# A change to a kernel

A Trainium2 kernel in raw Bass. Each change is traced through the code before it is run; then its result is given, and at the end why.

## The inputs

From the reference program:

~~~python
D_MODEL = 1024
BATCH = 1
SEQ = 512
DEPTH = 2
HEAD_DIM = 64
A_HEADS = 8
A_KV_HEADS = 2
B_HEADS = 8
B_KV_HEADS = 2
IDX_HEADS = 8
IDX_DIM = 64
WINDOW = 128
BLOCK = 128
TOPK_MAX = 256
ROPE_THETA = 10000.0
D_FF = ((-(-8 * D_MODEL // 3)) + 255) // 256 * 256
ALPHA = (2.0 * DEPTH) ** 0.25
BETA = (8.0 * DEPTH) ** -0.25
A_Q = A_HEADS * HEAD_DIM
A_KV = A_KV_HEADS * HEAD_DIM
B_Q = B_HEADS * HEAD_DIM
B_KV = B_KV_HEADS * HEAD_DIM
I_Q = IDX_HEADS * IDX_DIM
I_K = IDX_DIM
I_W = IDX_HEADS
_PIECES = [A_Q, A_KV, A_KV, B_Q, B_KV, B_KV, I_Q, I_K]
SPLITS = [int(v) for v in np.cumsum(_PIECES)]
D_IN = SPLITS[-1] + I_W
kernel_name = "hybrid_swa_sink_dsa_deepnorm_adaln"
_drawn_inputs = setup_inputs
def setup_inputs(seed: int = 0) -> dict:
    key = jax.random.key(seed)
    ks = jax.random.split(key, 20)
    f32 = jnp.float32
    nrm = lambda k, shape, s: jax.random.normal(k, shape, f32) * s
    x = nrm(ks[0], (BATCH, SEQ, D_MODEL), 1.0)
    c = nrm(ks[1], (BATCH, D_MODEL), 1.0)
    offset = jax.random.randint(ks[2], (BATCH, 1), 0, 1024, dtype=jnp.int32)
    positions = offset + jnp.arange(SEQ, dtype=jnp.int32)[None, :]
    w_ada = nrm(ks[3], (DEPTH, D_MODEL, 6 * D_MODEL), 0.5 * D_MODEL ** -0.5)
    b_ada = nrm(ks[4], (DEPTH, 6 * D_MODEL), 0.01)
    col_scale = np.ones((D_IN,), np.float32)
    col_scale[SPLITS[1]:SPLITS[2]] = BETA
    col_scale[SPLITS[4]:SPLITS[5]] = BETA
    w_in = nrm(ks[5], (DEPTH, D_MODEL, D_IN), D_MODEL ** -0.5) * jnp.asarray(col_scale)
    attn_sinks = nrm(ks[6], (DEPTH, A_HEADS), 1.0)
    g_a = 1.0 + nrm(ks[7], (DEPTH, A_Q), 0.02)
    g_b = 1.0 + nrm(ks[8], (DEPTH, B_Q), 0.02)
    w_o = nrm(ks[9], (DEPTH, A_Q + B_Q, D_MODEL), BETA * (A_Q + B_Q) ** -0.5)
    ln1_g = 1.0 + nrm(ks[10], (DEPTH, D_MODEL), 0.02)
    ln1_b = nrm(ks[11], (DEPTH, D_MODEL), 0.02)
    w_gate = nrm(ks[12], (DEPTH, D_MODEL, D_FF), D_MODEL ** -0.5)
    w_up = nrm(ks[13], (DEPTH, D_MODEL, D_FF), D_MODEL ** -0.5)
    w_down = nrm(ks[14], (DEPTH, D_FF, D_MODEL), BETA * D_FF ** -0.5)
    ln2_g = 1.0 + nrm(ks[15], (DEPTH, D_MODEL), 0.02)
    ln2_b = nrm(ks[16], (DEPTH, D_MODEL), 0.02)
    return {"x": x, "c": c, "positions": positions, "w_ada": w_ada, "b_ada": b_ada,
            "w_in": w_in, "attn_sinks": attn_sinks, "g_a": g_a, "g_b": g_b, "w_o": w_o,
            "ln1_g": ln1_g, "ln1_b": ln1_b, "w_gate": w_gate, "w_up": w_up, "w_down": w_down,
            "ln2_g": ln2_g, "ln2_b": ln2_b}
def setup_inputs(seed=0):
    import zlib
    import numpy as np
    out = dict(_drawn_inputs(seed))
    spreads = {}
    factors = {'attn_sinks': 4.013, 'g_a': 6.032, 'g_b': 5.72}
    for name, (base, spread) in spreads.items():
        noise = np.random.default_rng([zlib.crc32(name.encode()), seed]).standard_normal(out[name].shape)
        drawn = base * np.exp(spread * noise) if base else spread * noise
        out[name] = __import__('jax').numpy.asarray(drawn.astype(out[name].dtype))
    for name, factor in factors.items():
        out[name] = (out[name] * factor).astype(out[name].dtype)
    return out
~~~

## The kernel

This version passes the check below. Parts that the changes do not touch are left out, as marked.

~~~python
from contextlib import ExitStack
import numpy as np
import concourse.bass as bass
from concourse import mybir
F32 = mybir.dt.float32
F32R = mybir.dt.float32r
I32 = mybir.dt.int32
ALU = mybir.AluOpType
ACT = mybir.ActivationFunctionType
P = 128
D_MODEL, SEQ, DEPTH = 1024, 512, 2
HD = 64
HEADS = 8
# ... lines 14 to 20 left out
T = SEQ // P
KD = D_MODEL // P
# ... lines 23 to 28 left out
CP = tuple(KD // k for k in CK)
C0P = tuple(sum(CP[:c]) for c in range(5))
# ... lines 31 to 34 left out
RING = 4
# ... lines 36 to 40 left out
BANKS = {0: 0, 1: 4, 2: 0, 3: 0, WO0: 0, WO1: 4, DN00: 0, DN01: 4, DN10: 4, DN11: 0}
# ... lines 42 to 48 left out
QB_BANK = 5
# ... lines 50 to 59 left out
ASIDE_FROM = 3 * KD + 4
# ... lines 61 to 82 left out
def build_trunk(nc, x, c_col, positions, inv_freq, weights, w_ada, b_ada, b_gate, ln_col, ln_row, sinks, g_col, out):
    with ExitStack() as ctx:
        def sb(name, shape, dt=F32, on=ctx):
            return on.enter_context(nc.sbuf_tensor(name, shape, dt))
        def sem(name):
            return ctx.enter_context(nc.semaphore(name))
        bank = [ctx.enter_context(nc.psum_tensor(f"bank{i}", [P, 512], F32)) for i in range(8)]
# ... lines 90 to 96 left out
        ada_w = sb("ada_w", [P, RING, PW])
# ... lines 98 to 104 left out
        cos_t = sb("cos_t", [P, T, HD])
        sin_t = sb("sin_t", [P, T, HD])
# ... lines 107 to 112 left out
        nsink = sb("nsink", [P, DEPTH, HEADS])
# ... lines 114 to 126 left out
        with ExitStack() as att:
            pq = sb("pq", [P, 2, T, 512], on=att)
            pk = sb("pk", [P, T, 256], on=att)
            v_b = sb("v_b", [P, T, P + HD], on=att)
            v_a = sb("v_a", [P, T, P + HD], on=att)
# ... lines 132 to 139 left out
        angles = pq[:, 1, 0:2]
# ... lines 141 to 154 left out
        raw_in = [sem(f"raw_in{i}") for i in range(RING)]
        ada_first_in = [sem(f"ada_first_in{i}") for i in range(2 * KD)]
# ... lines 157 to 162 stand in the diff
        out_done = sem("out_done")
        consts = sem("consts")
# ... lines 165 to 173 left out
        h_hi = sem("h_hi")
        h_lo = sem("h_lo")
        proj_evac = sem("proj_evac")
# ... lines 177 to 179 left out
        roped = sem("roped")
# ... lines 181 to 183 left out
        rotated = sem("rotated")
# ... lines 185 to 212 left out
        ada_used = sem("ada_used")
# ... lines 214 to 217 left out
        mod_reduced = sem("mod_reduced")
# ... lines 219 to 238 left out
        def wait_phase(eng, l, q, t):
            if place(q, t) < T - 1:
                eng.wait_ge(tile_done, l * 33 + 3 * q + place(q, t) + 1)
            else:
                eng.wait_ge(piece_used, used(l, PHASES[q][0] + PHASES[q][1] - 1))
# ... lines 244 to 249 left out
        def parts_free(eng, stage, t):
            back = 2 if stage == 0 else 1
            if stage > 0 or t >= back:
                eng.wait_ge(h_hi, at_tile(stage, t) - back)
                eng.wait_ge(h_lo, at_tile(stage, t) - back)
        def at_tile(stage, t):
# ... lines 256 to 261 stand in the diff
            return 64 * l + 8 * u + h + 1
        def at_unit(l, u):
# ... lines 264 to 289 left out
        def rope_views(c, t):
            heads = (8, 4, 8, 2, 8)[c]
            v = pk[:, t, 0:heads * HD] if c in (1, 3) else pq[:, (c // 2) % 2, t, :]
# ... lines 293 to 306 stand in the diff
        block = ctx.enter_context(nc.Block())
        @block.sync
# ... lines 309 to 334 left out
        def _(pool):
            fetched = [2 * KD]
            def ada_fetch(upto):
                while fetched[0] < upto:
                    n = fetched[0]
                    pool.wait_ge(ada_used, n - RING + 1)
                    if n < 2 * KD + RING:
                        pool.wait_ge(mod_reduced, 2)
                    pool.dma_start(ada_w[:, n % RING, :], w_ada[n // KD, n % KD]).then_inc(ada_in[n % RING], 16)
                    fetched[0] += 1
            def rsqrt(l, r):
                n = rs_index(l, r)
                pool.wait_ge(rs_asked, n + 1)
# ... lines 348 to 354 stand in the diff
                    pool.wait_ge(roped, at_roped(l, c, t) - 1)
                rotate(nc.gpsimd, c, t).then_inc(rotated, 1)
                pool.wait_ge(rotated, at_roped(l, c, t))
                rotate_sum(nc.gpsimd, c, t).then_inc(roped, 1)
            def gain(l, j):
                p = l * NP + WO_P + j
                pool.wait_ge(raw_in[p % RING], 16 * (p // RING + 1))
                for cols, g in gained(p):
                    m = nc.gpsimd.tensor_scalar(w_raw[:, p % RING, cols], w_raw[:, p % RING, cols], g, None, ALU.mult)
# ... lines 364 to 370 left out
            def affine(stage, t):
                pool.wait_ge(row_in, 32 * stage)
                pool.wait_ge(x_transposed, at_tile(stage, t))
                for half in range(2):
                    cols = slice(half * HALF, (half + 1) * HALF)
                    m = nc.gpsimd.tensor_tensor(xs[:, t, cols], xs[:, t, cols], g_row[:, cols], ALU.mult)
# ... lines 377 to 382 left out
            def ln_rows(stage):
                if stage > 1:
                    pool.wait_ge(affine_done, at_tile(stage - 2, T - 1))
                pool.dma_start(g_row[:], ln_row[stage - 1, 0:1, :].to_broadcast([P, D_MODEL])).then_inc(row_in, 16)
                pool.dma_start(b_row[:], ln_row[stage - 1, 1:2, :].to_broadcast([P, D_MODEL])).then_inc(row_in, 16)
# ... lines 388 to 407 left out
                    summed += 1
            for l in range(DEPTH):
# ... lines 410 to 429 stand in the diff
                    if i in ROPE_AT:
                        rope(l, 4, ROPE_AT.index(i))
                    if i == ROPE_AT[-1]:
                        pool.wait_ge(roped, at_roped(l, 4, T - 1))
                        pool.dma_start(scratch[:], b_gate[2 * l].to_broadcast([P, D_MODEL])).then_inc(gate_in[0], 16)
# ... lines 435 to 445 left out
                if l == 0:
# ... lines 447 to 453 left out
                    ada_fetch(6 * DEPTH * KD)
# ... lines 455 to 458 left out
        def _(pe):
# ... lines 460 to 467 left out
            def transpose_x(stage, t, b0):
# ... lines 469 to 471 left out
                else:
                    pe.wait_ge(xhat_ready, at_tile(stage - 1, t))
                if t >= 2:
                    pe.wait_ge(h_scaled_dve, scaled_dve(stage, t - 2))
                    pe.wait_ge(h_scaled_act, at_tile(stage, t - 2))
# ... lines 477 to 510 left out
            def accumulate(l, q, j0, j1, a_hi, a_lo, nk, width, wait_tile, wait_rows=None):
                p0, n = PHASES[q]
                for j in range(j0, j1):
# ... lines 514 to 517 left out
                    for t in range(T):
# ... lines 519 to 521 left out
                        for kk in range(nk):
                            k = j * nk + kk
                            cols = slice(kk * width, (kk + 1) * width)
                            m = split_product(bank[BANKS[q] + t][:, 0:width], a_hi[:, k, rows], a_lo[:, k, rows],
# ... lines 526 to 529 left out
                        elif j == n - 1:
                            m.then_inc(tile_done, 1)
            def finish_tile(l, q, t, a_hi, a_lo, wait_tile):
# ... lines 533 to 536 left out
                for j in range(n - 4, n):
# ... lines 538 to 540 left out
                    for kk in range(2):
                        k = 2 * j + kk
                        cols = slice(kk * 512, (kk + 1) * 512)
                        m = split_product(bank[BANKS[q] + t][:], a_hi[:, k, rows], a_lo[:, k, rows],
# ... lines 545 to 549 left out
            def project_first(l):
                p0, n = PHASES[0]
                def block(t, j):
# ... lines 553 to 555 left out
                    if j == 0:
                        pe.wait_ge(h_lo, at_tile(2 * l, t))
# ... lines 558 to 560 left out
                    for kk in range(CK[0]):
                        k = j * CK[0] + kk
                        cols = slice(kk * CW[0], (kk + 1) * CW[0])
                        m = split_product(bank[BANKS[0] + t][:], hT_hi[:, k, rows], hT_lo[:, k, rows],
# ... lines 565 to 567 left out
                    elif j == n - 1:
# ... lines 569 to 583 left out
            def project(l, c, j0, j1):
                def wait_tile(t):
                    if c == 1:
# ... lines 587 to 593 stand in the diff
                rows = slice(t * P, (t + 1) * P)
                for j in range(2, n):
# ... lines 596 to 598 left out
                    for kk in range(CK[2]):
                        k = j * CK[2] + kk
                        cols = slice(kk * CW[2], (kk + 1) * CW[2])
                        m = split_product(bank[BANKS[2] + t][:], hT_hi[:, k, rows], hT_lo[:, k, rows],
# ... lines 603 to 607 left out
            def project_keys(l, j, tiles):
                p = PHASES[3][0] + j
                s = slot(l, p)
                for t in tiles:
# ... lines 612 to 618 stand in the diff
                        cols = slice(kk * CW[3], (kk + 1) * CW[3])
                        m = split_product(bank[BANKS[3] + t][:, 0:CW[3]], hT_hi[:, k, rows], hT_lo[:, k, rows],
# ... lines 621 to 623 left out
                    elif j == CP[3] - 1:
                        m.then_inc(tile_done, 1)
            def wait_bank2(l, before):
                kind, n = before
                if kind == "y":
                    pe.wait_ge(yT_hi, at_unit(l, n))
                    pe.wait_ge(yT_lo, at_unit(l, n))
# ... lines 631 to 643 stand in the diff
                        pe.wait_ge(qk_ready, at_chunk(l, 2, 0))
                else:
# ... lines 646 to 650 left out
            def transpose_keys(l, c, t):
                pe.wait_ge(roped_dve, at_roped(l, c, t))
                if t == 0:
# ... lines 654 to 660 stand in the diff
            def index_scores(l, i, h0, h1):
                t = IDX_TILES[i]
                for h in range(h0, h1):
                    n = 24 * l + 8 * i + h
                    if i == 0 and h < 3:
                        pe.wait_ge(qk_ready, at_chunk(l, 1, 0))
                    elif i == 0 and h == 3:
                        pe.wait_ge(qk_ready, at_chunk(l, 1, T - 1))
# ... lines 669 to 671 left out
                    pe.matmul(index_bank(h)[:, 0:(t + 1) * P], qT[g:g + HD, 0, h // 2, t * P:(t + 1) * P],
                              kiT[g:g + HD, 0:(t + 1) * P], start=True, stop=True).then_inc(idx_scored, 1)
            def head_scores(l, u, h):
                kind, t = UNITS[u]
                lo, hi = keys_of(UNITS[u])
# ... lines 677 to 687 stand in the diff
                    pe.wait_ge(keys_zeroed, 2 * (l + 1))
                a = int(kind == "A")
# ... lines 690 to 701 left out
            def head_values(l, u, h):
                kind, t = UNITS[u]
                lo, hi = keys_of(UNITS[u])
                wait_pT(pe, l, u, h)
                if h == 0:
# ... lines 707 to 713 stand in the diff
                w = P if h < HEADS - 1 else HD
                for b in range(nb):
                    m = pe.matmul(bank[u % 2][:, h * HD:h * HD + w], pT[:, h % PT_RING, b * P:(b + 1) * P],
# ... lines 717 to 724 left out
            def project_qb(l, t, j):
                p = PHASES[4][0] + j
# ... lines 727 to 733 stand in the diff
                    k = j * CK[4] + kk
                    cols = slice(kk * CW[4], (kk + 1) * CW[4])
# ... lines 736 to 739 left out
                elif j == CP[4] - 1:
                    m.then_inc(tile_done, 1)
            def out_first(l, t):
# ... lines 743 to 746 left out
                elif t == 3:
# ... lines 748 to 784 left out
            def gate_up(l, g):
# ... lines 786 to 804 left out
                if g == 0:
                    for half in range(2):
                        pe.wait_ge(h_lo, at_tile(2 * l + 1, 2 * half + 1))
# ... lines 808 to 826 left out
            def down(l, g, half):
# ... lines 828 to 832 left out
                def wait_tile(t):
                    if q == DN00 and t == 0:
                        pe.wait_ge(h_scaled_dve, scaled_dve(2 * l + 1, T - 1))
                        pe.wait_ge(h_scaled_act, at_tile(2 * l + 1, T - 1))
                        pe.wait_ge(z_done, at_z(l, WO0, T - 1))
                    elif q == DN00 and t == T - 1:
                        pe.wait_ge(mod_taken, ADA_COLUMNS)
                    elif q in (DN01, DN11) and t == 0:
# ... lines 841 to 843 left out
                    elif q == DN10:
# ... lines 845 to 864 left out
            for l in range(DEPTH):
# ... lines 866 to 881 left out
                for t in range(T):
                    transpose_q(l, 2, t)
# ... lines 884 to 890 stand in the diff
                project_qb(l, 0, 2)
                attention(l)
# ... lines 893 to 918 left out
        def _(act):
            conv = [0]
            def convert(l, upto):
                while conv[0] < min(l * NP + upto, DEPTH * NP):
                    p = conv[0]
                    if WO_P <= p % NP < WO_P + 8:
                        act.wait_ge(weight_gained, 8 * l + p % NP - WO_P + 1)
                    else:
                        act.wait_ge(raw_in[p % RING], 16 * (p // RING + 1))
                    act.wait_ge(piece_used, p + 1)
                    nc.scalar.activation(w_hi[:, p % RING, :], w_raw[:, p % RING, :], ACT.Copy).then_inc(hi_ready, 1)
                    conv[0] += 1
            def build_h(stage, t, b0, upto):
                act.wait_ge(coef_ready, stage + 1)
                act.wait_ge(x_transposed, at_tile(stage, t))
# ... lines 934 to 937 left out
                elif t == 0 and stage > 0:
# ... lines 939 to 945 left out
                convert(stage // 2, upto)
                act.wait_ge(h_scaled_act, at_tile(stage, t))
                act.wait_ge(h_scaled_dve, scaled_dve(stage, t))
                nc.scalar.activation(hT_hi[:, :, t * P:(t + 1) * P],
                                     h_part(stage, t)[:].rearrange("p (k s) -> p k s", k=KD), ACT.Copy)\
                    .then_inc(h_hi, 1)
            def evacuate(l, c, t):
                wait_phase(act, l, c, t)
                src = bank[QB_BANK if c == 4 else BANKS[c] + t]
                if c in (0, 2, 4):
                    if l > 0 and c == 0:
                        act.wait_ge(qk_transposed, at_chunk(l - 1, 4, t))
                    elif l > 0 and c == 2:
                        act.wait_ge(p_transposed, 64 * l)
                    nc.scalar.activation(pq[:, (c // 2) % 2, t, :], src[:], ACT.Copy).then_inc(proj_evac, 1)
                elif c == 1:
                    if l > 0:
                        act.wait_ge(qk_transposed, at_chunk(l - 1, 3, t))
                    for d in range(2):
                        nc.scalar.activation(pk[:, t, d * HD:(d + 1) * HD], src[:, 0:HD], ACT.Copy)
                    nc.scalar.activation(pk[:, t, P:2 * P], src[:, HD:HD + P], ACT.Copy)
                    nc.scalar.activation(v_b[:, t, 0:P], src[:, HD + P:HD + 2 * P], ACT.Copy)
                    nc.scalar.activation(v_b[:, t, P:P + HD], src[:, HD + P:2 * HD + P], ACT.Copy)
                    nc.scalar.activation(wi[:, t, :], src[:, HD + 2 * P:HD + 2 * P + HEADS], ACT.Copy,
                                         scale=HEADS ** -0.5 * HD ** -0.5).then_inc(proj_evac, 1)
                else:
                    act.wait_ge(qk_transposed, at_chunk(l, 1, t))
                    nc.scalar.activation(pk[:, t, 0:P], src[:, 0:P], ACT.Copy)
                    nc.scalar.activation(v_a[:, t, 0:P], src[:, P:2 * P], ACT.Copy)
                    nc.scalar.activation(v_a[:, t, P:P + HD], src[:, P:P + HD], ACT.Copy).then_inc(proj_evac, 1)
            def copy_q(l, c, t):
                act.wait_ge(qk_transposed, at_chunk(l, c, t))
# ... lines 978 to 982 left out
            def copy_keys(l, c):
                act.wait_ge(qk_transposed, at_chunk(l, c, T - 1))
# ... lines 985 to 1027 left out
            def attention(l):
                for i in range(64 + LAG_SPLIT):
# ... lines 1030 to 1038 left out
                    if i - 1 in QB_STEPS[CP[4] - 1::CP[4]]:
                        evacuate(l, 4, QB_STEPS.index(i - 1) // CP[4])
# ... lines 1041 to 1045 left out
                    if i in WO_AT:
                        convert(l, WO_P + WO_AT.index(i) + 1)
            def feed(l, g):
# ... lines 1049 to 1051 left out
                with act.Fori(0, FG[g] // 2) as i:
                    for f in range(2):
# ... lines 1054 to 1061 left out
                        act.wait_ge(gu_ready, i * 2 + (f0 + f + 1 + 2))
                        nc.scalar.activation(gu_hi[:, bass.ds(i * 2 + f, 1), :], gu[:, f:f + 1, :], ACT.Copy)\
# ... lines 1064 to 1074 stand in the diff
            act.wait_ge(rope_table, 1)
            for n in SUM_FIRST[0] + SUM_FIRST[1]:
# ... lines 1077 to 1080 left out
            nc.scalar.activation(angles[:, 1, 0:256], angles[:, 1, 0:256], ACT.Sin).then_inc(rope_table, 1)
            convert(0, 1)
            for t in range(T):
                build_h(0, t, 4, (0, 3, 4, 4)[t])
            for l in range(DEPTH):
                for c in range(2):
# ... lines 1087 to 1093 stand in the diff
                for t in range(T):
                    copy_q(l, 0, t)
                convert(l, C0P[3] + 1)
                copy_keys(l, 1)
                for n in range(6):
                    for h in range(4):
                        relu(l, n // 2, 4 * (n % 2) + h)
                    if n == 0:
                        convert(l, C0P[3] + 2)
                    elif n <= T:
                        evacuate(l, 2, n - 1)
                convert(l, C0P[4] + 3)
                for t in range(T):
                    evacuate(l, 3, t)
                for t in range(T):
                    copy_q(l, 2, t)
                convert(l, C0P[4] + 4)
# ... lines 1111 to 1113 left out
                for t in range(T):
                    convert(l, WO_P + 4 + t + 1)
                for t in range(2):
                    build_h(2 * l + 1, t, 0, 0)
                convert(l, GU_P[0] + 3)
# ... lines 1119 to 1121 left out
                act.wait_ge(h_lo, at_tile(2 * l + 1, T - 1))
                act.wait_ge(h_hi, at_tile(2 * l + 1, T - 1))
                act.dma_start(scratch[:], b_gate[2 * l + 1].to_broadcast([P, D_MODEL])).then_inc(gate_in[1], 16)
                convert(l, GU_P[1] + 4)
                feed(l, 1)
                convert(l, NP)
                if l + 1 < DEPTH:
                    for t in range(2):
                        build_h(2 * l + 2, t, 4, 0)
                    convert(l + 1, 3)
# ... lines 1132 to 1134 left out
        def _(dve):
# ... lines 1136 to 1138 left out
            def step(ins):
                steps[0] += 1
                ins.then_inc(dve_step, 1)
                dve.wait_ge(dve_step, steps[0])
            def convert(l, upto):
                while conv[0] < min(l * NP + upto, DEPTH * NP):
                    p = conv[0]
                    dve.wait_ge(hi_ready, p + 1)
                    if WO_P + 4 <= p % NP < WO_P + 8:
                        dve.wait_ge(weight_gained, 8 * l + p % NP - WO_P + 1)
                        dve.wait_ge(lo_ready, p)
                    nc.vector.tensor_tensor(w_lo[:, p % RING, :], w_raw[:, p % RING, :],
                                            w_hi[:, p % RING, :].bitcast(F32), ALU.subtract).then_inc(lo_ready, 1)
                    conv[0] += 1
            def ada_group(g, k0=0, k1=KD):
                for k in range(k0, k1):
                    n = g * KD + k
                    if k > 0:
                        dve.wait_ge(ada_used, n)
# ... lines 1158 to 1165 stand in the diff
                        cols = slice(half * HALF, (half + 1) * HALF)
                        done = 8 * g + 2 * i + half
                        out = ada_acc[:, g, cols] if n == VECTOR_FIRST[g][-1] else bank[half][:]
                        c = cc[:, 1, n % KD:n % KD + 1]
                        if i == 0:
                            if g > 0:
                                dve.wait_ge(ada_half, 8)
                            m = nc.vector.tensor_scalar(out, first_ada[n][:, cols], c, None, ALU.mult)
                        else:
                            dve.wait_ge(ada_half, done - 1)
                            m = nc.vector.scalar_tensor_tensor(out=out, in0=first_ada[n][:, cols], scalar=c,
                                                               in1=bank[half][:], op0=ALU.mult, op1=ALU.add)
                        m.then_inc(ada_half, 1)
            def ada_piece(n, k, g):
                dve.wait_ge(ada_in[n % RING], 16 * ((n - 2 * KD) // RING + 1))
                acc = ada_acc[:, acc_of(g), :]
                if k == 0:
                    if g == 11:
                        dve.wait_ge(gt_spread, 2)
                    elif g >= 2:
                        dve.wait_ge(mod_reduced, min(g - 1, ADA_COLUMNS))
                    nc.vector.tensor_scalar(acc, ada_w[:, n % RING, :], cc[:, 1, 0:1], None, ALU.mult)\
                        .then_inc(ada_used, 1)
                else:
                    nc.vector.scalar_tensor_tensor(out=acc, in0=ada_w[:, n % RING, :], scalar=cc[:, 1, k:k + 1],
                                                   in1=acc, op0=ALU.mult, op1=ALU.add).then_inc(ada_used, 1)
# ... lines 1192 to 1196 left out
            def h_coefficients(stage):
# ... lines 1198 to 1200 left out
                nc.vector.scalar_tensor_tensor(out=hcoef[:, stage, 0, :], in0=sc, scalar=1.0,
                                               in1=lnc[:, stage, 0, :], op0=ALU.add, op1=ALU.mult)
                step(nc.vector.scalar_tensor_tensor(out=hcoef[:, stage, 1, :], in0=sc, scalar=1.0,
                                                    in1=lnc[:, stage, 1, :], op0=ALU.add, op1=ALU.mult))
# ... lines 1205 to 1216 left out
            def scale_h(stage, t, b0):
                dve.wait_ge(x_transposed, at_tile(stage, t))
                parts_free(dve, stage, t)
                for k in range(dve_chunks(stage, t)):
                    m = nc.vector.tensor_scalar(h_part(stage, t)[:, k * P:(k + 1) * P],
                                                bank[b0 + 2 * (t % 2)][:, k * P:(k + 1) * P],
                                                hcoef[:, stage, 0, k:k + 1], hcoef[:, stage, 1, k:k + 1],
                                                ALU.mult, ALU.add)
                m.then_inc(h_scaled_dve, 1)
            def split_h(stage, t):
                dve.wait_ge(h_hi, at_tile(stage, t))
                cols = slice(t * P, (t + 1) * P)
# ... lines 1229 to 1239 stand in the diff
                n = 24 * l + 8 * i + h
                dve.wait_ge(relu_done, n + 1)
# ... lines 1242 to 1244 left out
                if h == 0:
                    nc.vector.tensor_scalar(sc, part, weight, None, ALU.mult).then_inc(idx_acc, 1)
                else:
                    nc.vector.scalar_tensor_tensor(out=sc, in0=part, scalar=weight, in1=sc, op0=ALU.mult, op1=ALU.add)\
                        .then_inc(idx_acc, 1)
                dve.wait_ge(idx_acc, n + 1)
                if h == HEADS - 1:
                    own = scores[:, SC_AT[t] + t * P:SC_AT[t] + w]
                    step(nc.vector.tensor_tensor(own, own, band[:, P:2 * P], ALU.add))
# ... lines 1254 to 1273 left out
            def top_mask(t):
                sc = scores[:, SC_AT[t]:SC_AT[t] + (t + 1) * P]
                dve.wait_ge(dve_step, top_step[t])
                step(nc.vector.tensor_scalar(sc, sc, CUT, NEG, ALU.is_gt, ALU.mult))
            def mask_scores(l, u, h):
# ... lines 1279 to 1284 left out
                else:
                    dve.wait_ge(qk_transposed, at_chunk(l, 2, T - 1))
                if h == 0 and u >= 2:
                    dve.wait_ge(probs, at_head(l, u - 2, 7))
                if kind == "A":
                    mask = band[:] if t > 0 else band[:, P:2 * P]
                    start = nsink[:, l, h:h + 1]
# ... lines 1292 to 1294 left out
                nc.vector.tensor_tensor_reduce(out=prob[:, n % P_RING, 0:hi - lo], in0=s_bank(n)[:, 0:hi - lo],
                                               in1=mask, scale=-(HD ** -0.5), scalar=start, op0=ALU.add,
# ... lines 1297 to 1303 left out
            def sink_difference(l, u):
                dve.wait_ge(masked, at_head(l, u, 7))
                nc.vector.tensor_tensor(es[:, u % 2, :], nmax[:, u % 2, :], nsink[:, l, :], ALU.subtract)\
# ... lines 1307 to 1336 left out
            def residual(l, q, t, first):
# ... lines 1338 to 1340 left out
                if q == WO0 and l > 0:
                    dve.wait_ge(affine_done, at_tile(2 * l - 1, t))
# ... lines 1343 to 1357 left out
            def normalise(l, second, t):
                r = rs_index(l, 8 + 4 * second + t)
                dve.wait_ge(rs_done, r + 1)
                nc.vector.tensor_scalar(xs[:, t, :], xs[:, t, :], mean_var[:, t, 0:1], rs_out[:, r:r + 1],
                                        ALU.subtract, ALU.mult).then_inc(xhat_ready, 1)
            def output_tile(t):
# ... lines 1364 to 1372 left out
                for half in range(2):
                    cols = slice(half * HALF, (half + 1) * HALF)
                    nc.vector.scalar_tensor_tensor(out=xs[:, t, cols], in0=xs[:, t, cols],
                                                   scalar=rs_out[:, r:r + 1], in1=b_row[:, cols],
                                                   op0=ALU.mult, op1=ALU.add).then_inc(out_ready, 1)
# ... lines 1378 to 1399 left out
            def affine(stage, t):
                dve.wait_ge(row_in, 32 * stage)
                dve.wait_ge(x_transposed, at_tile(stage, t))
                step(nc.vector.tensor_tensor(xs[:, t, :], xs[:, t, :], g_row[:], ALU.mult))
                nc.vector.tensor_tensor(xs[:, t, :], xs[:, t, :], b_row[:], ALU.add).then_inc(affine_done, 1)
                dve.wait_ge(affine_done, at_tile(stage - 1, t))
# ... lines 1406 to 1436 left out
            def rope_signs():
                dve.wait_ge(rope_table, 2)
                s = angles[:, 1, 0:128].rearrange("p (t d) -> p t d", t=T)
                c = angles[:, 1, 128:256].rearrange("p (t d) -> p t d", t=T)
                nc.vector.tensor_scalar(sin_t[:, :, 0:32], s, -1.0, None, ALU.mult)
                nc.vector.tensor_copy(sin_t[:, :, 32:64], s)
                nc.vector.tensor_copy(cos_t[:, :, 0:32], c)
                nc.vector.tensor_copy(cos_t[:, :, 32:64], c).then_inc(tables_ready, 1)
                dve.wait_ge(tables_ready, 1)
            def attention(l):
                for i in range(64 + LAG_SPLIT):
# ... lines 1448 to 1468 left out
                    if i in ASIDE_AT and l == 0:
                        n = ASIDE_FROM + ASIDE_AT.index(i)
                        ada_group(n // KD, n % KD, n % KD + 1)
                conv[0] += 4
            def feed(l, g):
# ... lines 1474 to 1482 left out
                def ada_pieces(i, acc, k0, k1):
                    for k in range(k0, k1):
                        n = 4 * KD + k
                        dve.wait_ge(ada_in[n % RING], i * (16 * KD // RING) + 16 * ((n - 2 * KD) // RING + 1))
                        if k == 0:
                            m = nc.vector.tensor_scalar(acc, ada_w[:, n % RING, :], cc[:, 1, 0:1], None, ALU.mult)
                        else:
                            dve.wait_ge(ada_used, i * KD + n)
                            m = nc.vector.scalar_tensor_tensor(out=acc, in0=ada_w[:, n % RING, :],
                                                               scalar=cc[:, 1, k:k + 1], in1=acc,
                                                               op0=ALU.mult, op1=ALU.add)
                        m.then_inc(ada_used, 1)
                for i0, i1 in ((0, 1), (1, 5), (5, 6)) if with_ada else ((0, FG[g] // 2),):
                    with dve.Fori(i0, i1) as i:
                        for f in range(2):
# ... lines 1498 to 1502 left out
                            nc.vector.tensor_tensor(gu[:, f, :], bank[GU_BANK[g] + 2 * f + 1][:], silu_g[:, f, :],
                                                    ALU.mult).then_inc(gu_ready, 1)
# ... lines 1505 to 1511 left out
                        if with_ada and i1 == 5:
                            dve.wait_ge(mod_reduced, i + 4)
                            nc.vector.tensor_tensor(mod[:, bass.ds(i + 4, 1), :],
                                                    bank[3][:, 0:KD].unsqueeze(1),
# ... lines 1516 to 1520 left out
            dve.wait_ge(consts, 4)
            nc.vector.sem_inc(ada_used, 2 * KD)
# ... lines 1523 to 1533 stand in the diff
                    convert(0, 1)
                if t == 1:
                    convert(0, 3)
# ... lines 1537 to 1559 stand in the diff
                for n in range(6):
                    for h in range(4):
# ... lines 1562 to 1568 stand in the diff
                top_rounds(0, EARLY_ROUNDS)
                convert(l, C0P[4] + 4)
                if l == 0:
# ... lines 1572 to 1575 left out
                convert(l, WO_P + 8)
# ... lines 1577 to 1588 left out
                convert(l, DN_P[0] + 5)
                take_gate(l, 1, 4)
                for t in range(2, T):
                    affine(2 * l + 1, t)
                    convert(l, DN_P[0] + 4 + t)
                for half in range(2):
                    q = DN00 + half
# ... lines 1596 to 1606 stand in the diff
                convert(l, NP)
                if l + 1 < DEPTH:
# ... lines 1609 to 1614 left out
def weight_pieces(w_in, w_o, w_gate, w_up, w_down):
# ... lines 1616 to 1621 left out
    for c, w in enumerate(chunks):
        for j in range(CP[c]):
            for kk in range(CK[c]):
                k = j * CK[c] + kk
                out[:, C0P[c] + j, :, kk * CW[c]:(kk + 1) * CW[c]] = w[:, k * P:(k + 1) * P]
    for half in range(2):
# ... lines 1628 to 1648 left out
def kernel(x, c, positions, w_ada, b_ada, w_in, attn_sinks, g_a, g_b, w_o,
# ... lines 1650 to 1655 left out
    (x, c, positions, w_ada, b_ada, w_in, attn_sinks, g_a, g_b, w_o, ln1_g, ln1_b, w_gate, w_up, w_down,
     ln2_g, ln2_b) = map(np.asarray, (x, c, positions, w_ada, b_ada, w_in, attn_sinks, g_a, g_b, w_o, ln1_g,
# ... lines 1658 to 1663 left out
    before = np.concatenate([np.stack([one, zero])[None], rows[:-1]])
    arrays = {
        "x": x.reshape(T, P, D_MODEL),
        "c_col": columns(c[0]),
        "positions": positions.reshape(T, P).T,
        "inv_freq": (ROPE_THETA ** (-np.arange(HD // 2) / (HD // 2))).astype(np.float32)[None],
# ... lines 1670 to 1688 left out
~~~

## The check

Each version is built for the chip and then run in the instruction-level simulator with its race detector on. The run must end, and the outputs must be finite and agree with the reference within bounds. A version can fail by a data race, a semaphore race, a deadlock, NaN or inf, wrong values, a read of memory that it has not written, or a refusal by the build. The simulator fills memory that was never written with NaN and refuses most reads of bytes that still belong to an earlier tile.

## Change 1, to the kernel above

~~~diff
--- before.py
+++ after.py
@@ -157,6 +157,7 @@
         ada_in = [sem(f"ada_in{i}") for i in range(RING)]
         x_in = [sem(f"x_in{i}") for i in range(T)]
         small_in = sem("small_in")
+        pos_in = sem("pos_in")
         row_in = sem("row_in")
         c_in = sem("c_in")
         out_ready = sem("out_ready")
@@ -256,6 +257,8 @@
             return T * stage + t + 1
         def at_chunk(l, c, t):
             return 20 * l + 4 * c + t + 1
+        def at_evac(l, c, t):
+            return at_chunk(l, c, t) - T
         def at_roped(l, c, t):
             return (12 * l if c % 2 == 0 else 8 * l) + 4 * (c // 2) + t + 1
         def at_head(l, u, h):
@@ -293,14 +296,15 @@
             parts = scratch if c % 2 == 0 else gt_row
             return heads, [a.rearrange("p (h d) -> p h d", h=heads)
                            for a in (v, parts[:, 0:heads * HD], parts[:, 512:512 + heads * HD])]
-        def rotate(engine, c, t):
+        def rotate(engine, c, t, src=None):
             heads, (v, a, b) = rope_views(c, t)
-            n = HD // 2
-            def over_heads(table, d0, d1):
-                return table[:, t, d0:d1].unsqueeze(1).to_broadcast([P, heads, d1 - d0])
-            engine.tensor_tensor(b[:, :, 0:n], v[:, :, n:HD], over_heads(sin_t, 0, n), ALU.mult)
-            engine.tensor_tensor(b[:, :, n:HD], v[:, :, 0:n], over_heads(sin_t, n, HD), ALU.mult)
-            return engine.tensor_tensor(a, v, over_heads(cos_t, 0, HD), ALU.mult)
+            if src is not None:
+                v = src[:].rearrange("p (h d) -> p h d", h=heads)
+            def over_heads(table):
+                return table[:, t, :].unsqueeze(1).to_broadcast([P, heads, HD])
+            halves = [x.rearrange("p h (two n) -> p h two n", two=2) for x in (v, b, over_heads(sin_t))]
+            engine.tensor_tensor(halves[1], halves[0][:, :, ::-1, :], halves[2], ALU.mult)
+            return engine.tensor_tensor(a, v, over_heads(cos_t), ALU.mult)
         def rotate_sum(engine, c, t):
             _, (v, a, b) = rope_views(c, t)
             return engine.tensor_tensor(v, a, b, ALU.add)
@@ -348,7 +352,7 @@
                 nc.gpsimd.tensor_tensor(rs_out[:, n:n + 1], rs_in[:, n:n + 1], minus_half[:], ALU.pow)\
                     .then_inc(rs_done, 1)
             def rope(l, c, t):
-                pool.wait_ge(proj_evac, at_chunk(l, c, t))
+                pool.wait_ge(proj_evac, at_evac(l, c, t))
                 if c == 0 and t == 0:
                     pool.wait_ge(h_lo, at_tile(2 * l, T - 1))
                 if at_roped(l, c, t) > 1:
@@ -410,20 +414,22 @@
                 if l == 0:
                     ada_fetch(2 * KD + 4 + RING)
                     pool.wait_ge(tables_ready, 1)
-                for t in range(T):
-                    rope(l, 0, t)
-                    if l == 0:
-                        ada_fetch(3 * KD + t + 1)
+                if l == 0:
+                    ada_fetch(3 * KD + 4)
+                else:
+                    for t in range(T):
+                        rope(l, 0, t)
                 pool.wait_ge(roped, at_roped(l, 0, T - 1))
                 for g in range(KV_HEADS):
                     other = slice((1 - g) * HD, (2 - g) * HD)
                     nc.gpsimd.memset(kT[other, :, g, :], 0.0).then_inc(keys_zeroed, 1)
                     pool.wait_ge(keys_zeroed, 2 * l + g + 1)
                 if l == 0:
-                    ada_fetch(ASIDE_FROM + RING)
-                    pool.wait_ge(small_in, 16 * 6)
+                    pool.wait_ge(small_in, 16 * 4)
                 for t in range(T):
                     rope(l, 2, t)
+                    if l == 0:
+                        ada_fetch(ASIDE_FROM + t + 1)
                 for i in range(64 + LAG_ROOT):
                     if i in ASIDE_AT and l == 0:
                         ada_fetch(ASIDE_FROM + RING + ASIDE_AT.index(i) + 1)
@@ -587,7 +593,10 @@
                         pe.wait_ge(h_scaled_dve, scaled_dve(2 * l, T - 1))
                         pe.wait_ge(h_scaled_act, at_tile(2 * l, T - 1))
                     else:
-                        pe.wait_ge(proj_evac, at_chunk(l, (None, None, 0, 2, 3)[c], t))
+                        if l == 0:
+                            pe.wait_ge(rotated, at_roped(l, 0, t))
+                        else:
+                            pe.wait_ge(proj_evac, at_evac(l, 0, t))
                 accumulate(l, c, j0, j1, hT_hi, hT_lo, CK[c], CW[c], wait_tile)
             def finish_queries(l, t):
                 p0, n = PHASES[2]
@@ -612,7 +621,7 @@
                     if t == 0:
                         wait_piece(l, p)
                     if j == 0:
-                        pe.wait_ge(proj_evac, at_chunk(l, 2, t))
+                        pe.wait_ge(proj_evac, at_evac(l, 2, t))
                     rows = slice(t * P, (t + 1) * P)
                     for kk in range(CK[3]):
                         k = j * CK[3] + kk
@@ -631,13 +640,13 @@
                 elif kind == "qb":
                     pe.wait_ge(qk_ready, at_chunk(l, 4, n))
                 else:
-                    pe.wait_ge(proj_evac, at_chunk(l, 3, T - 1))
+                    pe.wait_ge(proj_evac, at_evac(l, 3, T - 1))
                     if l == 0:
                         pe.wait_ge(mod_taken, 3)
             def transpose_q(l, c, t, before=None):
                 pe.wait_ge(roped, at_roped(l, c, t))
                 if c == 0:
-                    pe.wait_ge(proj_evac, at_chunk(l, 1, t))
+                    pe.wait_ge(proj_evac, at_evac(l, 1, t))
                 elif c == 2:
                     pe.wait_ge(idx_acc, 24 * (l + 1))
                     if t == T - 1:
@@ -654,7 +663,7 @@
                     if c == 1:
                         pe.wait_ge(qk_ready, at_chunk(l, 0, 1))
                     else:
-                        pe.wait_ge(proj_evac, at_chunk(l, 3, 0))
+                        pe.wait_ge(proj_evac, at_evac(l, 3, 0))
                 for j, b in enumerate((4, 5) if c == 1 else (0,)):
                     m = pe.transpose(bank[b][:, t * P:(t + 1) * P], pk[:, t, j * P:(j + 1) * P], ident[:])
                 m.then_inc(qk_transposed, 1)
@@ -677,11 +686,11 @@
                 n = 8 * u + h
                 if n < 2:
                     pe.wait_ge(qk_ready, at_chunk(l, 3, T - 1))
-                    pe.wait_ge(proj_evac, at_chunk(l, 3, T - 1))
+                    pe.wait_ge(proj_evac, at_evac(l, 3, T - 1))
                 else:
                     pe.wait_ge(masked, at_head(l, u, h) - (2 if n < QB_FREE else 3))
                 if n == QB_FREE:
-                    pe.wait_ge(proj_evac, at_chunk(l, 4, T - 1))
+                    pe.wait_ge(proj_evac, at_evac(l, 4, T - 1))
                 if kind == "B" and h == 0:
                     pe.wait_ge(qk_ready, at_chunk(l, 4, t))
                 if n == 0:
@@ -707,7 +716,7 @@
                     if u >= 2:
                         pe.wait_ge(y_ready, at_unit(l, u - 2))
                     else:
-                        pe.wait_ge(proj_evac, at_chunk(l, 3, T - 1))
+                        pe.wait_ge(proj_evac, at_evac(l, 3, T - 1))
                 v = v_a if kind == "A" else v_b
                 g = 64 * (h % 2)
                 nb = (hi - lo) // P
@@ -727,7 +736,7 @@
                 if t == 0:
                     wait_piece(l, p)
                 if j == 0 and t > 0:
-                    pe.wait_ge(proj_evac, at_chunk(l, 4, t - 1))
+                    pe.wait_ge(proj_evac, at_evac(l, 4, t - 1))
                 rows = slice(t * P, (t + 1) * P)
                 s = slot(l, p)
                 for kk in range(CK[4]):
@@ -884,7 +893,7 @@
                 for j in range(2):
                     project_qb(l, 0, j)
                 if l == 0:
-                    pe.wait_ge(proj_evac, at_chunk(l, 3, 2))
+                    pe.wait_ge(proj_evac, at_evac(l, 3, 2))
                     reduce_mod(2, 2)
                 for t in range(T):
                     transpose_keys(l, 3, t)
@@ -1064,11 +1073,11 @@
                             .then_inc(gu_hi_ready, 1)
                 conv[0] += 4 * (FG[g] // 2)
             act.dma_start(cc[:, 0, :], c_col).then_inc(c_in, 16)
+            act.dma_start(angles[:, 0, 0:32], inv_freq.to_broadcast([P, 32])).then_inc(pos_in, 16)
+            act.dma_start(angles[:, 0, 32:36].bitcast(I32), positions).then_inc(pos_in, 16)
             for dst, src in ((modb[:], b_ada), (lnc[:], ln_col), (gcol[:], g_col)):
                 act.dma_start(dst, src).then_inc(small_in, 16)
             act.dma_start(nsink[:], sinks.to_broadcast([P, DEPTH, HEADS])).then_inc(small_in, 16)
-            act.dma_start(angles[:, 0, 0:32], inv_freq.to_broadcast([P, 32])).then_inc(small_in, 16)
-            act.dma_start(angles[:, 0, 32:36].bitcast(I32), positions).then_inc(small_in, 16)
             act.wait_ge(c_in, 16)
             nc.scalar.activation(cc[:, 1, :], cc[:, 0, :], ACT.Silu).then_inc(rope_table, 1)
             nc.scalar.sem_inc(gate_read, 2)
@@ -1087,7 +1096,8 @@
                     if c == 1:
                         convert(l, C0P[2] + 2)
                     for t in range(T):
-                        evacuate(l, c, t)
+                        if (l, c) != (0, 0):
+                            evacuate(l, c, t)
                         if c == 0 and t == 1:
                             convert(l, C0P[1] + 2)
                     convert(l, C0P[c + 1] + 3 + c)
@@ -1158,8 +1168,8 @@
                     ada_piece(n, k, g)
             def first_vector(g):
                 for i, n in enumerate(VECTOR_FIRST[g]):
-                    if (g, i) == (0, 3):
-                        dve.wait_ge(small_in, 16 * 6)
+                    if (g, i) == (0, 1):
+                        dve.wait_ge(pos_in, 16 * 2)
                         rope_tables()
                     dve.wait_ge(ada_first_in[n], 16)
                     for half in range(2):
@@ -1229,11 +1239,21 @@
                 nc.vector.tensor_tensor(hT_lo[:, :, cols], h_part(stage, t)[:].rearrange("p (k s) -> p k s", k=KD),
                                         hT_hi[:, :, cols].bitcast(F32), ALU.subtract).then_inc(h_lo, 1)
             def rope(l, c, t):
-                dve.wait_ge(proj_evac, at_chunk(l, c, t))
+                dve.wait_ge(proj_evac, at_evac(l, c, t))
                 if at_roped(l, c, t) > 1:
                     dve.wait_ge(roped_dve, at_roped(l, c, t) - 1)
                 step(rotate(nc.vector, c, t))
                 rotate_sum(nc.vector, c, t).then_inc(roped_dve, 1)
+            def rope_direct(t):
+                wait_phase(dve, 0, 0, t)
+                if t == 0:
+                    dve.wait_ge(h_hi, at_tile(0, T - 1))
+                    dve.wait_ge(h_lo, at_tile(0, T - 1))
+                else:
+                    dve.wait_ge(roped, at_roped(0, 0, t) - 1)
+                rotate(nc.vector, 0, t, bank[BANKS[0] + t]).then_inc(rotated, 1)
+                dve.wait_ge(rotated, at_roped(0, 0, t))
+                rotate_sum(nc.vector, 0, t).then_inc(roped, 1)
             def add_index_head(l, i, h):
                 t = IDX_TILES[i]
                 w = (t + 1) * P
@@ -1523,11 +1543,12 @@
             dve.wait_ge(rope_table, 1)
             first_vector(0)
             first_vector(1)
-            dve.wait_ge(small_in, 16 * 6)
+            dve.wait_ge(small_in, 16 * 4)
             take_mod(0, 2)
+            rope_signs()
+            step(nc.vector.tensor_scalar(nsink[:], nsink[:], -1.0, None, ALU.mult))
             take_mod(1, 3)
             h_coefficients(0)
-            rope_signs()
             for t in range(T):
                 scale_h(0, t, 4)
                 if t == 0:
@@ -1537,23 +1558,23 @@
                 split_h(0, t)
                 if t == 1:
                     convert(0, 4)
-            step(nc.vector.tensor_scalar(nsink[:], nsink[:], -1.0, None, ALU.mult))
             for l in range(DEPTH):
                 convert(l, 4)
                 if l == 0:
+                    for t in range(2):
+                        rope_direct(t)
+                    convert(l, C0P[1] + 1)
                     ada_group(2, 0, 2)
-                    convert(l, C0P[1] + 1)
+                    convert(l, C0P[1] + 2)
+                    for t in range(2, T):
+                        rope_direct(t)
+                    convert(l, C0P[1] + 3)
                     ada_group(2, 2, 4)
-                    convert(l, C0P[1] + 2)
+                    convert(l, C0P[1] + 4)
                     ada_group(2, 4, 6)
-                    convert(l, C0P[1] + 4)
+                    convert(l, C0P[2] + 1)
                     ada_group(2, 6, 8)
-                convert(l, C0P[2] + 1)
-                if l == 0:
-                    ada_group(3, 0, 2)
                 convert(l, C0P[2] + 2)
-                if l == 0:
-                    ada_group(3, 2, 4)
                 for t in range(T):
                     rope(l, 1, t)
                 convert(l, C0P[3])
@@ -1562,7 +1583,11 @@
                         add_index_head(l, n // 2, 4 * (n % 2) + h)
                     if n < 2:
                         convert(l, C0P[3] + n + 1)
+                    elif l == 0 and n >= 3:
+                        ada_group(3, n - 3, n - 2)
                 convert(l, C0P[4] + 2)
+                if l == 0:
+                    ada_group(3, 3, 4)
                 for t in range(T):
                     rope(l, 3, t)
                 convert(l, C0P[4] + 3)
@@ -1596,11 +1621,13 @@
                     convert(l, PHASES[q][0] + PHASES[q][1] + (3, 2)[half])
                     for t in range(T):
                         residual(l, q, t, True)
-                    if l == 0:
-                        ada_group(10 + half)
+                    if (l, half) == (0, 0):
+                        ada_group(10)
                 convert(l, GU_P[1] + 4)
                 feed(l, 1)
                 convert(l, DN_P[1] + 5)
+                if l == 0:
+                    ada_group(11)
                 for t in range(T):
                     convert(l, DN_P[1] + 5 + t)
                     residual(l, DN10, t, False)
~~~

### Trace

1. The diff in order.
- New semaphore `pos_in`.
- New `at_evac` = `at_chunk` − 4.
- `rotate`: two multiplies instead of three, a reversed `::-1` view, optional PSUM source.
- Pool: `rope` waits `at_evac`; no `rope(0,0,t)` in layer 0; `ada_fetch` counts moved; `small_in` 96 becomes 64.
- PE: every printed `proj_evac` wait uses `at_evac`; phase 2 in layer 0 waits `rotated`.
- ACT: position DMAs count on `pos_in`; `evacuate(0,0,t)` is skipped.
- DVE: `rope_tables` at (0,1), new `rope_direct`, `rope_signs` and the `nsink` negation earlier, ada groups 2 and 3 respread, group 11 after `feed(0,1)`.

2. `proj_evac` counts. ACT now skips four increments. The first is evacuate(0,1,0), giving 1; `at_evac(0,1,0)` = 5−4 = 1. Middle: (0,3,3) is 16−4 = 12, after chunks 1, 2 and 3. Last of layer 0: (0,4,3) = 16. Layer 1 starts at `at_evac(1,0,0)` = 21−4 = 17, the 17th increment. `at_evac(0,0,t)` would be at most 0 and satisfied at once; is it used? `project` takes `pe.wait_ge(rotated, at_roped(l, 0, t))` in layer 0, and pool's rope(0,0) is behind `else`. No vacuous wait is printed.

3. Who frees banks 0..3 for phase 2? Phases 0 and 2 both use `BANKS` 0. Formerly ACT's evacuation freed bank t. Now both bank readers are the multiplies in `rotate`, and the later one carries `.then_inc(rotated, 1)`. VectorE is strict FIFO, so t+1 on `rotated` follows both reads of bank t. PE waits t+1. Tile 0 needs 1, tile 3 needs 4. No PE write meets the DVE read.

4. Can two engines' increments satisfy one wait on `rotated` or `roped`? DVE gives 1..4 in layer 0. Pool's first increment on either is in rope(0,2,0), which waits `roped` ≥ `at_roped(0,2,0)−1` = 4. DVE's `roped` 4 follows `rotated` 4. Pool then continues at 5, and layer 1 starts at 13 after 12. Every value has one possible source.

5. `rope_direct` data. `wait_phase(dve, 0, 0, t)` orders the bank read after the matmuls. The products go to `scratch`, and the question is whether an h part is still being read there: `h_hi` ≥ 4 and `h_lo` ≥ 4 close that for t=0. For t>0, `roped` ≥ t holds the overwrite of `scratch` until the previous sum is complete. The sum waits `rotated` t+1, so the same-engine read-after-write on which the Trainium skill's VectorE page insists on a wait is covered; the first product is an earlier instruction still. The sum writes `pq[:, 0, t, :]`, while `angles` is plane 1. Pool's rope(0,2) reuses `scratch` after `roped` 4.

6. Is the new view legal and equal? With 8 heads the source is [64,8], [−32,2], [1,32] past the partition, three free dimensions. The operand is `halves[0][:, :, ::-1, :]`: half 0 of `b` gets v[32:64]·sin[0:32], half 1 gets v[0:32]·sin[32:64], as in the two old lines. The tables broadcast over heads with step 0. The skill's DVE operands page gives `s3s3d3_tt` three 3-D patterns, and partitions sit in the channel count, so three free dimensions fit. Backward steps on VectorE reads are measured in the SBUF page; for GpSimd it does not say specifically. Only one input is in PSUM, outputs are fp32 in SBUF, and pool's call has no `src`. Whether the slicing accepts −1 is not settled by printed lines; some risk remains.

7. Tables before use. `rope_signs` ends with `tables_ready` ≥ 1 waited on DVE, ahead of `rope_direct`. It waits `rope_table` 2, from ACT's Sin after its SUM_FIRST loop; ACT's lines there are partly left out, but formerly Sin also came before ACT's `build_h`. Moving the wait ahead of `take_mod(1,3)` matters only if ACT needs that, and printed lines show no such need. The body of `rope_tables` is left out. Its two DMA inputs are covered by `pos_in` 32.

8. `small_in`: three loads plus `nsink` give 64. DVE waits 64 before negating `nsink`; pool waits 64. No printed 96 remains.

9. Does DVE block before its phase 0 weights? `convert(l, 4)` covers pieces 0..3, all of phase 0, and all four `split_h` precede. So `rope_direct(0)` and (1) need nothing later from DVE. Phase 1 pieces follow at counts 5, 6, 7, 8. ACT's piece 5 needs piece 1 used, which PE reaches in phase 0. No circle forms.

10. Pool's ring. Fetching up to 24: piece 23 needs `ada_used` 20, met by groups (2,0,2) and (2,2,4). Up to 28: piece 27 needs 24, met by (2,6,8). Then pool waits `roped` 4, already passed on DVE. After rope(0,2,0), piece 28 needs 25, given at DVE n=3; after t=1, piece 29 needs 26 at n=4; after t=2, piece 30 needs 27 at n=5; after t=3, piece 31 needs 28 from `ada_group(3, 3, 4)`. Could DVE n=3..5 wait for pool's rope 2? The index heads need `relu_done`, queries of chunk 0 and keys of chunk 1; PE's `transpose_q(l,2,t)` itself waits `idx_acc` 24. Pool's rope 2 is only consumed afterwards. DVE's `convert` to 16 needs pieces up to 15, with piece 11 used, in phase 2. The count ends at 32 = `ASIDE_FROM + RING`, which the attention loop expects.

11. Group 3 coverage: k = 0, 1, 2 at n = 3, 4, 5, then 3. ASIDE starts at 28, k=4. None is lost or doubled. `acc_of(3)` reuse still waits `mod_reduced` 2.

12. Group 11, moved behind `feed(0,1)`. Pool's `ada_fetch(6 * DEPTH * KD)` stops at piece 92 until `ada_used` 89, the first step of group 11. Does `feed(0,1)` need pool meanwhile? Its printed `ada_in` wait stands in `ada_pieces`, which likely runs only under `with_ada`; pool's later printed helpers, rsqrt and layer rows, serve work that comes after group 11. DN00's wait `mod_taken, ADA_COLUMNS` already preceded group 10, so it cannot include 11. PE's reduction of group 11 is in left-out lines; if it stood before the second `gate_up`, this would hang. The diff leaves it alone, and the consumer is layer 1's gate. Nothing printed gives the cycle.

13. Moved `nsink` step: `step` counts dynamically and `top_step` is recorded, so the earlier count shift is harmless in printed lines.

14. Weighing. The riskiest new access is DVE's direct read of banks 0..3 against PE's phase 2; `pe.wait_ge(rotated, at_roped(l, 0, t))` closes it. What remains is a possible deadlock around group 11, then the build's view of the reversed slice. The forecast is a pass.

Verdict before the run: it passes the check (chance of passing: 77 in 100).

### Result

The version passed the check. It also gave the right result on a Trainium2 chip.

## Why change 1 passed

A near version failed with a data race:

~~~text
RaceCondition: Single-core race (core 0)
READ(ada_w) without proper synchronization with prior op WRITE(ada_w) that updates ada_in0 to 64, but this READ only waited on ada_in0 >= 48. The prior op is SDMA packets on SWDGE queue 0 (qPoolDynamic) engines 0,1,2,3,4,5,6,7,8,9,10,11,12,13,14,15 (#12 on engine 0).
Prior Instruction I-209 :  PL DMACopy wait:S[ada_used]>=25 out=[dt.float32@ada_w_set:[[4096, 128], [1, 1024]]] in=[dt.float32@in_w_ada_set+3670016:[[1024, 128], [1, 1024]]] queue=qPoolDynamic mode=Copy oob_is_err=True cce_op=AluOpType.bypass single_packet=False ant_dge_precooked=False  update:S[ada_in0]+=16
[cut]
~~~

From that version to this one:

~~~diff
--- before.py
+++ after.py
@@ -354,4 +354,6 @@
             def rope(l, c, t):
                 pool.wait_ge(proj_evac, at_evac(l, c, t))
+                if c == 0 and t == 0:
+                    pool.wait_ge(h_lo, at_tile(2 * l, T - 1))
                 if at_roped(l, c, t) > 1:
                     pool.wait_ge(roped, at_roped(l, c, t) - 1)
@@ -1573,10 +1575,5 @@
                     convert(l, C0P[2] + 1)
                     ada_group(2, 6, 8)
-                convert(l, C0P[2] + 1)
-                if l == 0:
-                    ada_group(3, 0, 2)
                 convert(l, C0P[2] + 2)
-                if l == 0:
-                    ada_group(3, 2, 4)
                 for t in range(T):
                     rope(l, 1, t)
~~~

The change could most easily have broken in the four-slot ring of `ada_w`. `ada_piece` waits for a fixed value of `ada_in`, and every read counts on `ada_used`, which releases the slot, so each piece may be read only once, before its slot is refilled.

In the passing version, `ada_group(3, n - 3, n - 2)` reads pieces 24, 25 and 26 at n = 3, 4 and 5, and `ada_group(3, 3, 4)` reads 27. The next reads start at `ASIDE_FROM` = 28.

The near version also kept `ada_group(3, 0, 2)` and `ada_group(3, 2, 4)`, so pieces 24 to 27 of group 3 were read twice. The message fits. I-209 loads from offset 3670016 = 28 × 131072, which is piece 28 in slot 0. It waits `ada_used` ≥ 28 − 4 + 1 = 25, which the first read of piece 24 already gives, and it raises `ada_in0` to 64. The reader that waits only for 48 is a read of piece 24, since 16 · (8 // 4 + 1) = 48. The message does not name the instruction, but it is likely the second read, at n = 3.

The deciding rule comes from the code: a slot is released by the count of reads. The message confirms it. The restored `h_lo` wait in pool's `rope` plays no part in this message; its absence alone was not run.

The trace in hindsight. The forecast was right. Steps 10 and 11 decided it: pieces 28 to 31 need `ada_used` 25 to 28, and "None is lost or doubled" is the very property that the near version lacks. Steps 2 to 4 recount correctly, with `at_evac(1,0,0)` = 17 and `roped` 1 to 4 from DVE, then 5 from pool. 

Step 12 rested on the left-out bodies of `feed` and the left-out PE reduction, step 13 on the unseen recording of `top_step`, step 7 on the unseen `rope_tables`, and the piece counts of step 10 on left-out `CK`. The pass settles the doubts about the `::-1` view and about a deadlock around group 11. The chip run shows the right result there too.

To carry over. When reads of a ring are moved to other places in a schedule, list every piece number that the new and the remaining calls read. Where every read counts toward the slot's release, a piece read twice has already counted toward it at the first read, and its fixed arrival wait does not cover the refill.
